# A change to a kernel

A Trainium2 kernel in Tile for eight cores. Each change is traced through the code before it is run; then its result is given, and at the end why.

## The inputs

From the reference program:

~~~python
D_MODEL = 1024
BATCH = 1
SEQ = 1024
DEPTH = 2
N_A = DEPTH // 2
N_B = DEPTH - N_A
N_HEADS = 16
HEAD_DIM = D_MODEL // N_HEADS
CONV_W = 31
FFN_DIM = 2816
FFN_CONV_W = 3
PLE_DIM = 256
Q_BLOCK = 128
LN_EPS = 1e-5
DN_ALPHA = (2.0 * DEPTH) ** 0.25
DN_BETA = (8.0 * DEPTH) ** -0.25
kernel_name = "yoco_conformer_stickbreaking_hybrid"
_drawn_inputs = setup_float32
def setup_float32(seed: int = 0) -> dict:
    key = jax.random.key(0)
    ks = jax.random.split(key, 32)
    D, F = D_MODEL, FFN_DIM
    def nrm(k, shape, scale):
        return jax.random.normal(k, shape, jnp.float32) * scale
    return {
        "x": nrm(ks[0], (BATCH, SEQ, D), 1.0),
        "p": nrm(ks[1], (DEPTH, BATCH, SEQ, PLE_DIM), 1.0),
        "a_pw1_w": nrm(ks[2], (N_A, D, 2 * D), D ** -0.5),
        "a_pw1_b": nrm(ks[3], (N_A, 2 * D), 0.02),
        "a_dw_w": nrm(ks[4], (N_A, CONV_W, D), CONV_W ** -0.5),
        "a_dw_b": nrm(ks[5], (N_A, D), 0.02),
        "a_ln_g": 1.0 + nrm(ks[6], (N_A, D), 0.02),
        "a_ln_b": nrm(ks[7], (N_A, D), 0.02),
        "a_pw2_w": nrm(ks[8], (N_A, D, D), D ** -0.5 * DN_BETA),
        "a_pw2_b": nrm(ks[9], (N_A, D), 0.02),
        "b_wq": nrm(ks[10], (N_B, D, D), D ** -0.5),
        "kv_wk": nrm(ks[11], (D, D), D ** -0.5),
        "kv_wv": nrm(ks[12], (D, D), D ** -0.5 * DN_BETA),
        "b_wo": nrm(ks[13], (N_B, D, D), D ** -0.5 * DN_BETA),
        "ln_mix_g": 1.0 + nrm(ks[14], (DEPTH, D), 0.02),
        "ln_mix_b": nrm(ks[15], (DEPTH, D), 0.02),
        "ffn_w_up": nrm(ks[16], (DEPTH, D, F), D ** -0.5),
        "ffn_w_gate": nrm(ks[17], (DEPTH, D, F), D ** -0.5),
        "ffn_conv_w": nrm(ks[18], (DEPTH, FFN_CONV_W, F), FFN_CONV_W ** -0.5),
        "ffn_conv_b": nrm(ks[19], (DEPTH, F), 0.02),
        "ffn_w_down": nrm(ks[20], (DEPTH, F, D), F ** -0.5 * DN_BETA),
        "ple_w_gate": nrm(ks[21], (DEPTH, D, D), D ** -0.5),
        "ple_w_proj": nrm(ks[22], (DEPTH, PLE_DIM, D), PLE_DIM ** -0.5 * DN_BETA),
        "ln_ffn_g": 1.0 + nrm(ks[23], (DEPTH, D), 0.02),
        "ln_ffn_b": nrm(ks[24], (DEPTH, D), 0.02),
    }
def setup_float32(seed=0):
    import zlib
    import numpy as np
    out = dict(_drawn_inputs(seed))
    spreads = {}
    factors = {'a_pw1_b': 8.0,
     'a_dw_b': 6.757,
     'a_ln_g': 62.629,
     'a_ln_b': 66.828,
     'a_pw2_b': 23.549,
     'ffn_conv_b': 8.0}
    for name, (base, spread) in spreads.items():
        noise = np.random.default_rng([zlib.crc32(name.encode()), seed]).standard_normal(out[name].shape)
        drawn = base * np.exp(spread * noise) if base else spread * noise
        out[name] = __import__('jax').numpy.asarray(drawn.astype(out[name].dtype))
    for name, factor in factors.items():
        out[name] = (out[name] * factor).astype(out[name].dtype)
    return out
def setup_inputs():
    return {k: jnp.asarray(v).astype(jnp.bfloat16) for k, v in setup_float32(0).items()}
~~~

## The kernel

This version passes the check below. Parts that the changes do not touch are left out, as marked.

~~~python
import numpy as np
import ml_dtypes
import concourse.bass as bass
from concourse import mybir
BF = mybir.dt.bfloat16
F32 = mybir.dt.float32
F16 = mybir.dt.float16
ACTF = mybir.ActivationFunctionType
OP = mybir.AluOpType
ALPHA = float((2.0 * 2) ** 0.25)
EPS = 1e-5
MASKV = -60000.0
# ... lines 13 to 29 left out
def _constants():
    i = np.arange(128)
    ident = np.eye(128)
# ... lines 33 to 43 left out
def kernel(tc, ins, outs):
    nc = tc.nc
    G8 = [list(range(8))]
# ... lines 47 to 50 left out
    pid_sp = nc.sync.partition_id()
    pid_pl = nc.gpsimd.partition_id()
# ... lines 53 to 59 left out
    ):
        def big(name):
            return PS.tile([128, 2, 512], F32, name=name, tag="big", bufs=3)
        def sm(name):
            return PS.tile([128, 512], F32, name=name, tag="sm", bufs=2)
# ... lines 65 to 67 left out
        def sync_dep(ins, on):
            tc.add_manual_dep(
                ins.ins, on.ins.name, mybir.DependencyInfo(mybir.DependencyClass.Sync, mybir.DependencyReason.DATA)
            )
        bulk = []
        def load(out_ap, in_ap, after=None):
            d = nc.sync.dma_start(out=out_ap, in_=in_ap)
            if after is not None:
                sync_dep(d, after)
            if len(bulk) >= 3:
                sync_dep(d, bulk[-3])
            bulk.append(d)
        def load_xtok(h, q):
# ... lines 81 to 84 left out
            o = h * 512 + q * 256
            nc.sync.dma_start(out=t[:], in_=ins["x"][0, o:o + 256, :].rearrange("(a p) d -> p a d", p=128))
            return t
        x_tok = {}
# ... lines 89 to 98 stand in the diff
        x_tok[0, 1] = load_xtok(0, 1)
        for s in (1, 0):
            nc.sync.dma_start(out=pw1[:, :, s, :], in_=pw1src[:, :, s, bass.ds(pid_sp * 128, 128)])
        x_tok[1, 0] = load_xtok(1, 0)
        x_tok[1, 1] = load_xtok(1, 1)
        ident = cb[:, 0, :]
# ... lines 105 to 109 left out
        meanf = cf[:, 128:256]
        neghalf = cf[:, 256:320]
        epsf = cf[:, 320:322]
        onesf = cf[:, 322:450]
# ... lines 114 to 130 stand in the diff
            psb = ps[:].bitcast(BF)
            nc.tensor.transpose(psb[:, 0:128], rows[:], ident)
            nc.vector.tensor_copy(vT[:, c0:c0 + n], psb[:, 0:n])
        vtrans(vrow, 0, 34)
# ... lines 135 to 145 left out
        PT = 24
        diag = U2.tile([128, PT, 128], BF, name="diag", offset=8192)
        for k in range(PT):
            nc.vector.tensor_scalar(diag[:, k, :], ident, vT[:, k:k + 1], None, OP.mult)
        HGO = 8192 + PT * 256
# ... lines 151 to 167 stand in the diff
            t = P.tile([128, 3, 512], BF, name=f"hsend{h}")
            nc.gpsimd.memset(t[96:128, 2, :], 0.0)
            hsend.append(t)
        vrow2 = P.tile([128, 128], BF, name="vrow2")
        nc.vector.memset(vrow2[:], 0.0)
        nc.gpsimd.dma_start(out=vrow2[24:32, :], in_=ins["a_ln_g"][0].rearrange("(k p) -> k p", p=128))
        nc.gpsimd.dma_start(out=vrow2[32:40, :], in_=ins["a_ln_b"][0].rearrange("(k p) -> k p", p=128))
        for m in range(3):
            r0 = m * 6
            nc.gpsimd.dma_start(
                out=vrow2[r0:r0 + 6, 0:MW[m]],
                in_=ins["ffn_conv_w"].rearrange("l k f -> (l k) f")[:, m * 128:m * 128 + MW[m]],
            )
            r1 = 18 + m * 2
            nc.gpsimd.dma_start(out=vrow2[r1:r1 + 2, 0:MW[m]], in_=ins["ffn_conv_b"][:, m * 128:m * 128 + MW[m]])
        def load_sq(name, src, tag, after=None):
            t = P.tile([128, 8, D], BF, name=name, tag=tag)
            v = src.rearrange("(k p) n -> p k n", p=128)
# ... lines 186 to 213 stand in the diff
        def load_ug(l, after=None):
            t = P.tile([128, 8, 2, FS], BF, name=f"wug{l}", tag="wug")
            for i, nm in enumerate(("ffn_w_gate", "ffn_w_up")):
                v = ins[nm][l].rearrange("(k p) f -> p k f", p=128)
# ... lines 218 to 228 stand in the diff
                t = U.tile([128, 3, D], BF, name=f"wd{l}_{R}", offset=R * 6144)
                base = R * FS
                load(
                    t[:, 0:2, :], ins["ffn_w_down"][l, base:base + 256, :].rearrange("(m p) n -> p m n", p=128),
                    after if R == rs[0] else None,
                )
# ... lines 235 to 247 stand in the diff
            t = P.tile([128, 512], F32, name=f"r0{h}", tag="r", bufs=2)
            nc.gpsimd.tensor_scalar(t[:], xres[h][:], ALPHA, None, OP.mult)
            nc.gpsimd.tensor_tensor(t[:], t[:], pw2b[:], OP.add)
            r0.append(t)
        convps = {}
        def conv_dve(h):
            acc = U2.tile([128, 512], F32, name=f"acc{h}", tag="acc", bufs=2, offset=0)
            for k in range(PT, TAPS):
                o = 512 * h + k + 2
                if k == PT:
                    nc.vector.tensor_scalar(acc[:], hg[:, o:o + 512], vT[:, k:k + 1], dwb, OP.mult, OP.add)
                else:
                    nc.vector.scalar_tensor_tensor(
# ... lines 261 to 276 stand in the diff
            for k in range(8):
                i = nc.tensor.matmul(pm[:, 0:64], meanw, src[:, k, :], start=(k == 0), stop=(k == 7))
                ev = ev or i
            for k in range(8):
# ... lines 281 to 286 stand in the diff
            nc.vector.tensor_copy(mu[:], pm[:, 0:64])
            pv = P.tile([64, 2], F32, name=f"cpv{h}", tag="cpv")
            nc.vector.tensor_copy(pv[:], pm[0:64, 64:66])
            v = P.tile([64, 1], F32, name=f"cvv{h}", tag="cvv")
            nc.vector.scalar_tensor_tensor(v[:], pv[:, 0:1], pv[:, 0:1], pv[:, 1:2], op0=OP.mult, op1=OP.subtract)
            vi = nc.vector.tensor_scalar(v[:], v[:], -1.0, EPS, OP.mult, OP.add)
            rs = P.tile([64, 1], F32, name=f"crs{h}", tag="crs")
            nc.gpsimd.tensor_tensor(rs[:], v[:], neghalf[0:64, 0:1], OP.pow)
            dg = P.tile([64, 64], F32, name=f"cdg{h}", tag="cdg")
# ... lines 296 to 302 stand in the diff
            for q in range(2):
                nc.vector.tensor_tensor(
                    xr[:, q * 4:q * 4 + 4], xc[:, q * 4:q * 4 + 4],
                    pm[:, 128:192].unsqueeze(1).to_broadcast([128, 4, 64]), OP.mult,
# ... lines 307 to 320 stand in the diff
            mv = P.tile([128, 2], F32, name=f"mv{nm}", tag="mv", bufs=2)
            nc.vector.bn_aggr(mv[:], st[:])
            yield
            pp = sm(f"pp{nm}")
            nc.tensor.matmul(pp[:, 0:2], onesf, epsf, start=True, stop=False)
            nc.tensor.matmul(pp[:, 0:2], pairf, mv[:], start=False, stop=True)
            pv = P.tile([128, 2], F32, name=f"pv{nm}", tag="pv", bufs=2)
            nc.vector.tensor_copy(pv[:], pp[:, 0:2])
            dm = P.tile([128, 1], F32, name=f"dm{nm}", tag="dm", bufs=2)
            nc.vector.tensor_tensor(dm[:], mv[:, 0:1], pv[:, 0:1], OP.subtract)
            v = P.tile([128, 1], F32, name=f"v{nm}", tag="v", bufs=2)
            vi = nc.vector.scalar_tensor_tensor(v[:], dm[:], dm[:], pv[:, 1:2], op0=OP.mult, op1=OP.add)
            rs = P.tile([128, 1], F32, name=f"rs{nm}", tag="rs", bufs=2)
            nc.gpsimd.tensor_tensor(rs[:], v[:], neghalf[:, 0:1], OP.pow)
            yg = P.tile([128, 512], F32, name=f"yg{nm}", tag="yg", bufs=2)
            with tc.issue_after(vi.ins):
                nc.vector.scalar_tensor_tensor(yg[:], y[:], pv[:, 0:1], bc[gname][:, l, :], op0=OP.subtract, op1=OP.mult)
            xo = P.tile([128, 512], BF, name=f"xo{nm}", tag="xo", bufs=4)
            for q in range(2):
                nc.vector.scalar_tensor_tensor(
                    xo[:, q * 256:q * 256 + 256], yg[:, q * 256:q * 256 + 256], rs[:],
                    bc[bname][:, l, q * 256:q * 256 + 256], op0=OP.mult, op1=OP.add,
                )
            xos[nm] = xo
            yield
        xos = {}
        def to_T(nm, xo, h):
            ps = sm(f"tr{nm}")
            psb = ps[:].bitcast(BF)[:, 0:512].rearrange("p (f a t) -> p f a t", f=4, a=2)
            for f in range(4):
                nc.tensor.transpose(psb[:, f].rearrange("p a t -> p (a t)"), xo[:, f * 128:(f + 1) * 128], ident)
            xt = P.tile([128, 8, 64], BF, name=f"xt{nm}", tag=f"xt{h}", bufs=2)
            dst = xt[:].rearrange("p (a f) t -> p f a t", a=2)
            nc.vector.tensor_copy(dst, psb)
            return xt
        def allgather(cc, sem, dst, src):
            inc = cc.remote_dma_broadcast_einops(dst[:], src[:], remote_sem=sem, repeat="R p k t -> S p k (R t)")
            cc.wait_inc(sem, inc, acquire=[dst[:]])
        def a2a(cc, sem, dst, src):
            inc = cc.remote_dma_broadcast_einops(
                dst[:], src[:], remote_sem=sem, rearrange="R p (S t) -> S p R t", sizes={"t": 64}
            )
            cc.wait_inc(sem, inc, acquire=[dst[:]])
# ... lines 364 to 375 stand in the diff
            nc.vector.tensor_scalar(t0[0:M], Gt[0:M, m, c0 - 2:c0 + 510], cw(l, 0, m), cbias(l, m), OP.mult, OP.add)
            t1 = U2.tile([128, 512], BF, name=f"t1_{l}{h}{m}", tag="t1", bufs=2, offset=6400 + 2048)
            nc.vector.scalar_tensor_tensor(
                t1[0:M], Gt[0:M, m, c0 - 1:c0 + 511], cw(l, 1, m), t0[0:M], op0=OP.mult, op1=OP.add
            )
            t2 = U2.tile([128, 512], BF, name=f"t2_{l}{h}{m}", tag="t2", bufs=2, offset=6400 + 4096)
            nc.vector.scalar_tensor_tensor(
                t2[0:M], Gt[0:M, m, c0:c0 + 512], cw(l, 2, m), t1[0:M], op0=OP.mult, op1=OP.add
            )
# ... lines 385 to 391 stand in the diff
            return Gt
        def a2a_h(cc, sem, HT, h):
            inc = cc.remote_dma_broadcast_einops(
                HT[:].rearrange("p r m t -> p (r m) t"), hsend[h][:], remote_sem=sem,
                rearrange="R p m (S t) -> S p (R m) t", sizes={"t": 64},
            )
            cc.wait_inc(sem, inc, acquire=[HT[:]])
        pT = P.tile([128, 2, 2, 128], BF, name="pT")
        def make_pT():
            for l in range(2):
                ps = sm(f"pT{l}")
                psb = ps[:].bitcast(BF)[:, 0:256].rearrange("p (k t) -> p k t", k=2)
                for k in range(2):
                    nc.tensor.transpose(psb[:, k, :], ptok[:, l, k * 128:(k + 1) * 128], ident)
                nc.vector.tensor_copy(pT[:, l], psb)
        def ple_r(l, h, xt, xo, plg, plp):
# ... lines 408 to 430 stand in the diff
                        nc.tensor.matmul(
# ... lines 432 to 493 stand in the diff
            wo = load_sq("wo", ins["b_wo"][0], "wsq")
        HT = [P.tile([128, 8, 3, 64], BF, name=f"HT0{h}", tag=f"HT{h}") for h in range(2)]
# ... lines 496 to 523 stand in the diff
                t = U.tile(shape, dt, name=name, offset=uo[0])
                uo[0] += (n + 63) // 64 * 64
                return t
            QT = ut([128, 1024], BF, "QT")
            KT = ut([128, 1024], BF, "KT")
# ... lines 529 to 533 left out
            WB0 = WB + 8 * 2048
            def qk(h):
                ps = big(f"qk{h}")
# ... lines 537 to 547 stand in the diff
                    for k in range(8):
                        nc.tensor.matmul(
# ... lines 550 to 569 stand in the diff
                S = [None]
                def z_step(J):
                    c0 = max(0, 128 * J - 512 * h)
                    z = big(f"z{h}{J}")
                    for e in range(2):
                        nc.tensor.matmul(
                            z[:, e, c0:512], KT[e * 64:e * 64 + 64, J * 128:(J + 1) * 128],
                            QT[e * 64:e * 64 + 64, 512 * h + c0:512 * h + 512], start=True, stop=False,
                            skip_group_check=True,
                        )
                    if 128 * J >= 512 * h:
                        for e in range(2):
                            nc.tensor.matmul(z[:, e, c0:c0 + 128], ident, maskt, start=False, stop=False, skip_group_check=True)
# ... lines 583 to 585 left out
                def n_step(J):
                    c0 = max(0, 128 * J - 512 * h)
# ... lines 588 to 590 left out
                    z, sp = zs[J], sps[J]
                    Sp = S[0]
                    for e in range(2):
                        nc.tensor.matmul(z[:, e, c0:512], negl, sp[:, e, c0:512], start=False, stop=Sp is None, skip_group_check=True)
                    if Sp is not None:
                        for e in range(2):
                            nc.tensor.matmul(z[:, e, cs:512], negone, Sp[:, e, cs:512], start=False, stop=True, skip_group_check=True)
                    if J > 0:
                        Sn = U.tile([128, 2, 512], BF, name=f"S{h}{J}", tag="S", bufs=2, offset=SB)
                        if Sp is None:
                            nc.vector.tensor_copy(Sn[:, :, c0:512], sp[:, :, c0:512])
                        else:
                            if diagb:
# ... lines 604 to 618 stand in the diff
                        z_step(J - 2)
                    late()
                    yield
            at = {}
            def attn_av(h):
                nj = 4 * (h + 1)
                av = sm(f"av{h}")
# ... lines 626 to 632 stand in the diff
                            start=(J == 0), stop=(J == nj - 1), skip_group_check=True,
                        )
                    yield
# ... lines 636 to 691 stand in the diff
            s = cc.sems
            def finish(h):
                inc = cc.remote_dma_broadcast_einops(OUT[h][:], xo[h][:], remote_sem=s[2 + h], repeat="R p f -> S p R f")
                cc.wait_inc(s[2 + h], inc, acquire=[OUT[h][:]])
                for nh in range(2):
                    nc.sync.dma_start(
# ... lines 698 to 722 stand in the diff
~~~

## The check

Each version is built for the chip and then run in the instruction-level simulator with its race detector on. The run must end, and the outputs must be finite and agree with the reference within bounds. A version can fail by a data race, a semaphore race, a deadlock, NaN or inf, wrong values, a read of memory that it has not written, or a refusal by the build. The simulator fills memory that was never written with NaN and refuses most reads of bytes that still belong to an earlier tile. Tile gives a tile its slot at its first write; tiles of one tag take their slots in the order in which the code first writes them, while other ready work may be reordered; a deadlock over slots is found when the kernel is built.

## Change 1, to the kernel above

~~~diff
--- before.py
+++ after.py
@@ -89,10 +89,10 @@
         x_tok[0, 0] = load_xtok(0, 0)
         vrow = P.tile([128, 128], BF, name="vrow")
         nc.vector.memset(vrow[:], 0.0)
-        nc.sync.dma_start(out=vrow[0:31, :], in_=ins["a_dw_w"][0])
-        nc.sync.dma_start(out=vrow[31:32, :], in_=ins["a_dw_b"][:, :])
-        nc.sync.dma_start(
-            out=vrow[32:34, :], in_=ins["a_pw1_b"][0].rearrange("(s n) -> s n", s=2)[:, bass.ds(pid_sp * 128, 128)]
+        nc.scalar.dma_start(out=vrow[0:31, :], in_=ins["a_dw_w"][0])
+        nc.scalar.dma_start(out=vrow[31:32, :], in_=ins["a_dw_b"][:, :])
+        nc.gpsimd.dma_start(
+            out=vrow[32:34, :], in_=ins["a_pw1_b"][0].rearrange("(s n) -> s n", s=2)[:, bass.ds(pid_pl * 128, 128)]
         )
         pw1 = U.tile([128, 8, 2, 128], BF, name="pw1", offset=36864)
         pw1src = ins["a_pw1_w"][0].rearrange("(k p) (s n) -> p k s n", p=128, s=2)
@@ -114,17 +114,23 @@
         x0T = []
         def load_xT(h):
             xT = P.tile([128, 8, 512], BF, name=f"x0T{h}", tag=f"XA{h}")
+            last = []
             for q in range(2):
                 ps = big(f"xtr{h}{q}")
-                psb = ps[:].bitcast(BF).rearrange("p a b -> p (a b)").rearrange("p (a k t) -> p k a t", a=2, k=8)
-                for a in range(2):
-                    for k in range(8):
-                        nc.tensor.transpose(psb[:, k, a, :], x_tok[h, q][:, a, k * 128:(k + 1) * 128], ident)
-                dst = xT[:, :, q * 256:(q + 1) * 256].rearrange("p k (a t) -> p k a t", a=2)
-                nc.vector.tensor_copy(dst[:, :, 0, :], psb[:, :, 0, :])
-                nc.scalar.copy(dst[:, :, 1, :], psb[:, :, 1, :])
+                psb = ps[:].bitcast(BF).rearrange("p b n -> p (b n)").rearrange("p (g k a t) -> p g k a t", g=2, k=4, a=2)
+                dst = xT[:, :, q * 256:(q + 1) * 256].rearrange("p (g k) (a t) -> p g k a t", g=2, a=2)
+                for g in range(2):
+                    for k in range(4):
+                        kk = g * 4 + k
+                        for a in range(2):
+                            nc.tensor.transpose(psb[:, g, k, a, :], x_tok[h, q][:, a, kk * 128:(kk + 1) * 128], ident)
+                    if g == 0:
+                        last.append(nc.vector.tensor_copy(dst[:, g], psb[:, g]))
+                    else:
+                        nc.scalar.copy(dst[:, g], psb[:, g])
             x0T.append(xT)
-        load_xT(0)
+            return last[-1]
+        ev_x0 = load_xT(0)
         vT = P.tile([128, 80], F32, name="vT")
         def vtrans(rows, c0, n):
             ps = sm(f"vps{c0}")
@@ -151,17 +157,26 @@
         hg = U2.tile([128, 32 + 1024], BF, name="hg", offset=HGO)
         nc.vector.memset(hg[:, 0:32], 0.0)
         SGO = HGO + 2112
+        def run(gen, n=None):
+            while n is None or n > 0:
+                if next(gen, done) is done:
+                    return
+                if n is not None:
+                    n -= 1
+        done = object()
         def glu(h):
             ps = big(f"glu{h}")
             for s in (1, 0):
                 for k in range(8):
                     nc.tensor.matmul(ps[:, s, :], pw1[:, k, s, :], x0T[h][:, k, :], start=(k == 0), stop=(k == 7))
+                    if k == 3 or (s == 1 and k == 7):
+                        yield
             sg = U2.tile([128, 512], BF, name=f"sg{h}", tag="sg", offset=SGO)
             nc.scalar.activation(sg[:], ps[:, 1, :], ACTF.Sigmoid, bias=bg)
             nc.vector.scalar_tensor_tensor(
                 hg[:, 32 + 512 * h:32 + 512 * h + 512], ps[:, 0, :], ba, sg[:], op0=OP.add, op1=OP.mult
             )
-        glu(0)
+        run(glu(0))
         load_xT(1)
         hsend = []
         for h in range(2):
@@ -186,28 +201,31 @@
             for q in range(4):
                 load(t[:, 2 * q:2 * q + 2, :], v[:, 2 * q:2 * q + 2, :], after if q == 0 else None)
             return t
-        pw2 = load_sq("pw2", ins["a_pw2_w"][0], "wsq")
         nc.sync.dma_start(out=cb[:, 1:5, :].rearrange("p a b -> p (a b)"), in_=cb_d[:, 128:640])
         nc.sync.dma_start(out=cf[:], in_=cf_d[:, :])
+        pw2 = load_sq("pw2", ins["a_pw2_w"][0], "wsq")
+        plg = load_sq("plg0", ins["ple_w_gate"][0], "plg")
         pw2b = U.tile([128, 512], BF, name="pw2b", offset=30720)
         for nh in range(2):
-            nc.sync.dma_start(
+            d = nc.gpsimd.dma_start(
                 out=pw2b[nh * 64:nh * 64 + 64, :], in_=ins["a_pw2_b"][0, nh * 512:nh * 512 + 512].partition_broadcast(64)
             )
+            if nh == 0:
+                sync_dep(d, ev_x0)
         xres = []
         for h in range(2):
             t = U.tile([128, 512], BF, name=f"xres{h}", offset=31744 + 1024 * h)
             for nh in range(2):
-                nc.sync.dma_start(
+                nc.gpsimd.dma_start(
                     out=t[nh * 64:nh * 64 + 64, :],
-                    in_=ins["x"][0, bass.ds(pid_sp * 64 + h * 512, 64), nh * 512:nh * 512 + 512],
+                    in_=ins["x"][0, bass.ds(pid_pl * 64 + h * 512, 64), nh * 512:nh * 512 + 512],
                 )
             xres.append(t)
         bc = {}
-        def load_bc(nm):
+        def load_bc(nm, eng=None):
             t = P.tile([128, 2, 512], BF, name=f"bc_{nm}")
             for nh in range(2):
-                nc.sync.dma_start(
+                (eng or nc.sync).dma_start(
                     out=t[nh * 64:nh * 64 + 64], in_=ins[nm][:, nh * 512:nh * 512 + 512].partition_broadcast(64)
                 )
             bc[nm] = t
@@ -218,11 +236,10 @@
                 for q in range(2):
                     load(t[:, 4 * q:4 * q + 4, i, :], v[:, 4 * q:4 * q + 4, :], after if i + q == 0 else None)
             return t
-        def load_ple(l, after=None):
-            g = load_sq(f"plg{l}", ins["ple_w_gate"][l], "plg", after)
+        def load_plp(l):
             pj = P.tile([128, 2, D], BF, name=f"plp{l}", tag="plp")
             load(pj[:], ins["ple_w_proj"][l].rearrange("(k p) n -> p k n", p=128))
-            return g, pj
+            return pj
         def load_wd(l, rs, after=None):
             ts = []
             for R in rs:
@@ -235,13 +252,13 @@
                 load(t[0:96, 2, :], ins["ffn_w_down"][l, base + 256:base + FS, :])
                 ts.append(t)
             return ts
-        load_bc("ln_mix_g")
-        load_bc("ln_mix_b")
+        load_bc("ln_mix_g", nc.gpsimd)
+        load_bc("ln_mix_b", nc.gpsimd)
         ptok = U.tile([128, 2, 256], BF, name="ptok", offset=33792)
         for h in range(2):
-            nc.sync.dma_start(
+            nc.gpsimd.dma_start(
                 out=ptok[h * 64:h * 64 + 64],
-                in_=ins["p"][:, 0, bass.ds(pid_sp * 64 + h * 512, 64), :].rearrange("l t f -> t l f"),
+                in_=ins["p"][:, 0, bass.ds(pid_pl * 64 + h * 512, 64), :].rearrange("l t f -> t l f"),
             )
         r0 = []
         for h in range(2):
@@ -261,16 +278,17 @@
                         acc[:], hg[:, o:o + 512], vT[:, k:k + 1], acc[:], op0=OP.mult, op1=OP.add
                     )
             return acc
-        def conv_pe(h, k0, k1):
-            if k0 == 0:
-                convps[h] = sm(f"dw{h}")
-            for k in range(k0, k1):
+        def conv_pe(h):
+            convps[h] = sm(f"dw{h}")
+            for k in range(PT):
                 o = 512 * h + k + 2
                 nc.tensor.matmul(convps[h][:], diag[:, k, :], hg[:, o:o + 512], start=(k == 0), stop=(k == PT - 1))
+                yield
         def conv_fin(h, acc):
             hc = P.tile([128, 512], BF, name=f"hc{h}", tag=f"asend{h}")
             nc.vector.tensor_tensor(hc[:], acc[:], convps[h][:], OP.add)
             return hc
+        evs, sls = {}, {}
         def cln_stats(h, src):
             pm = sm(f"cm{h}")
             ev = None
@@ -281,6 +299,8 @@
                 nc.tensor.matmul(pm[0:64, 64:65], src[:, k, :], meanw[:, 0:1], start=(k == 0), stop=(k == 7), skip_group_check=True)
             sq = U.tile([128, 8, 64], F32, name=f"csq{h}", tag="csq", offset=46080)
             nc.scalar.activation(sq[:], src[:], ACTF.Square)
+            evs["cln", h] = ev
+            yield
             for k in range(8):
                 nc.tensor.matmul(pm[0:64, 65:66], sq[:, k, :], meanf[:, 0:1], start=(k == 0), stop=(k == 7), skip_group_check=True)
             mu = P.tile([128, 64], F32, name=f"cmu{h}", tag="cmu")
@@ -296,7 +316,7 @@
             nc.vector.tensor_scalar(dg[:], ident[0:64, 0:64], rs[:], None, OP.mult)
             xc = U.tile([128, 8, 64], BF, name=f"cxc{h}", tag="cxc", bufs=2, offset=40960)
             nc.vector.tensor_tensor(xc[:], src[:], mu[:].unsqueeze(1).to_broadcast([128, 8, 64]), OP.subtract)
-            yield ev
+            yield
             nc.tensor.matmul(pm[:, 128:192], onesf[0:64, :], dg[:], start=True, stop=True, skip_group_check=True)
             xr = U.tile([128, 8, 64], BF, name=f"cxr{h}", tag="cxr", bufs=1, offset=43008)
             sl = U.tile([128, 8, 64], BF, name=f"csl{h}", tag="csl", bufs=2, offset=44032)
@@ -307,14 +327,16 @@
                 )
             for k in range(8):
                 nc.scalar.activation(sl[:, k, :], xr[:, k, :], ACTF.Silu, scale=lngT[:, k:k + 1], bias=lnbT[:, k:k + 1])
-            yield sl
-        def tok_mm(ps, lhs, rhs, nk, start=True, stop=True):
+            sls[h] = sl
+            yield
+        def tok_mm(ps, lhs, rhs, nk):
             for k in range(nk):
                 for nh in range(2):
                     nc.tensor.matmul(
                         ps[nh * 64:nh * 64 + 64, :], lhs(k), rhs(k)[:, nh * 512:nh * 512 + 512],
-                        start=(start and k == 0), stop=(stop and k == nk - 1), skip_group_check=True,
+                        start=(k == 0), stop=(k == nk - 1), skip_group_check=True,
                     )
+                yield
         def tok_ln(nm, l, y, gname, bname):
             st = P.tile([128, 6], F32, name=f"st{nm}", tag="st", bufs=2)
             nc.vector.bn_stats(st[:], y[:])
@@ -364,12 +386,14 @@
         def ffn_m(l, h, m, XT, wug, Gt):
             M = MW[m]
             ps = big(f"ug{l}{h}{m}")
-            ev = None
             for s in range(2):
                 for k in range(8):
-                    ev = nc.tensor.matmul(
+                    i = nc.tensor.matmul(
                         ps[0:M, s, :], wug[:, k, s, m * 128:m * 128 + M], XT[:, k, :], start=(k == 0), stop=(k == 7)
                     )
+                    evs["col", l, h, m] = i
+                    if k == 3 or (k == 7 and s == 0):
+                        yield
             c0 = 2 + 512 * h
             nc.scalar.copy(Gt[0:M, m, c0:c0 + 512], ps[0:M, 0, :])
             t0 = U2.tile([128, 512], BF, name=f"t0_{l}{h}{m}", tag="t0", bufs=2, offset=6400)
@@ -385,7 +409,10 @@
             s_ = U2.tile([128, 512], BF, name=f"s_{l}{h}{m}", tag="s_", bufs=2, offset=6400 + 6144)
             nc.scalar.activation(s_[0:M], t2[0:M], ACTF.Silu)
             nc.vector.tensor_tensor(hsend[h][0:M, m, :], s_[0:M], ps[0:M, 1, :], OP.mult)
-            return ev
+            yield
+        def col(l, h, XT, wug, Gt):
+            for m in range(3):
+                yield from ffn_m(l, h, m, XT, wug, Gt)
         def make_G(l):
             Gt = U2.tile([128, 3, 1028], BF, name=f"G{l}", offset=0)
             nc.vector.memset(Gt[:, :, 0:2], 0.0)
@@ -408,23 +435,18 @@
             xa = P.tile([128, 512], F32, name=f"xa{l}{h}", tag="xa", bufs=2)
             nc.gpsimd.tensor_scalar(xa[:], xo[:], ALPHA, None, OP.mult)
             ps = big(f"ple{l}{h}")
-            tok_mm(ps[:, 1, :], lambda k: pT[:, l, k, h * 64:h * 64 + 64], lambda k: plp[:, k, :], 2)
-            tok_mm(ps[:, 0, :], lambda k: xt[:, k, :], lambda k: plg[:, k, :], 3, stop=False)
-            yield
-            tok_mm(ps[:, 0, :], lambda k: xt[:, k + 3, :], lambda k: plg[:, k + 3, :], 5, start=False)
+            yield from tok_mm(ps[:, 1, :], lambda k: pT[:, l, k, h * 64:h * 64 + 64], lambda k: plp[:, k, :], 2)
+            yield from tok_mm(ps[:, 0, :], lambda k: xt[:, k, :], lambda k: plg[:, k, :], 8)
             th = P.tile([128, 512], F32, name=f"th{l}{h}", tag="th")
             nc.scalar.activation(th[:], ps[:, 0, :], ACTF.Tanh, scale=0.5)
             nc.vector.scalar_tensor_tensor(th[:], th[:], 1.0, ps[:, 1, :], op0=OP.add, op1=OP.mult)
             rr = P.tile([128, 512], F32, name=f"r{l}{h}", tag="r", bufs=2)
             nc.vector.scalar_tensor_tensor(rr[:], th[:], 0.5, xa[:], op0=OP.mult, op1=OP.add)
             r[h] = rr
-            yield
         dnps = {}
-        def down_mm(l, h, HT, wd, R0, R1):
-            if R0 == 0:
-                dnps[h] = big(f"dn{l}{h}")
-            ps = dnps[h]
-            for R in range(R0, R1):
+        def down(l, h, HT, wd):
+            ps = big(f"dn{l}{h}")
+            for R in range(8):
                 for m in range(3):
                     M = MW[m]
                     for nh in range(2):
@@ -432,62 +454,86 @@
                             ps[nh * 64:nh * 64 + 64, 0, :], HT[0:M, R, m, :], wd[R][0:M, m, nh * 512:nh * 512 + 512],
                             start=(R == 0 and m == 0), stop=(R == 7 and m == 2), skip_group_check=True,
                         )
-        def add_res(nm, r, ps):
-            y = P.tile([128, 512], F32, name=f"y{nm}", tag="y", bufs=2)
-            nc.vector.tensor_tensor(y[:], r[:], ps[:, 0, :], OP.add)
-            return y
-        def mix_out(l, h, lhs, w, resid):
+                yield
+            nm = "bd"[l] + str(h)
+            add_res(nm, r[h], ps, h)
+            ln[h] = tok_ln(nm, l, y[h], "ln_ffn_g", "ln_ffn_b")
+            next(ln[h])
+        def add_res(nm, r, ps, h):
+            t = P.tile([128, 512], F32, name=f"y{nm}", tag="y", bufs=2)
+            nc.vector.tensor_tensor(t[:], r[:], ps[:, 0, :], OP.add)
+            y[h] = t
+        def mix(l, h, lhs, w, resid):
             ps = big(f"mx{l}{h}")
-            tok_mm(ps[:, 0, :], lhs, lambda k: w[:, k, :], 8)
-            return add_res(f"m{l}{h}", resid, ps)
+            yield from tok_mm(ps[:, 0, :], lhs, lambda k: w[:, k, :], 8)
+            nm = "ac"[l] + str(h)
+            add_res(nm, resid[:], ps, h)
+            ln[h] = tok_ln(nm, l, y[h], "ln_mix_g", "ln_mix_b")
+            next(ln[h])
+        def fin_ln(nm, h):
+            next(ln[h])
+            xo[h] = xos[nm]
+        def gather(nm, h, sem, dst):
+            xT[h] = to_T(nm, xo[h], h)
+            allgather(cc, sem, dst, xT[h])
         xT, xo, r, ln, y = {}, {}, {}, {}, {}
         C1 = [P.tile([128, 8, 64], BF, name=f"C1{h}", tag=f"C{h}") for h in range(2)]
         X1 = [P.tile([128, 8, 512], BF, name=f"X1{h}", tag=f"XB{h}") for h in range(2)]
         with tc.collective(replica_groups=G8, shared_outs=[t[:] for t in C1 + X1], sems=4) as cc:
             s = cc.sems
             acc = conv_dve(0)
-            conv_pe(0, 0, PT)
+            run(conv_pe(0))
             hc = conv_fin(0, acc)
             a2a(cc, s[0], C1[0], hc)
-            glu(1)
-            vtrans(vrow2, 34, 40)
-            acc = conv_dve(1)
-            conv_pe(1, 0, 6)
+            g = glu(1)
+            run(g, 3)
             gc = cln_stats(0, C1[0])
-            ev = next(gc)
-            plg, plp = load_ple(0, after=ev)
-            conv_pe(1, 6, 18)
-            sl0 = next(gc)
-            conv_pe(1, 18, PT)
-            hc = conv_fin(1, acc)
-            a2a(cc, s[1], C1[1], hc)
-            y[0] = mix_out(0, 0, lambda k: sl0[:, k, :], pw2, r0[0])
-            ln[0] = tok_ln("a0", 0, y[0], "ln_mix_g", "ln_mix_b")
-            next(ln[0])
-            make_pT()
-            gc = cln_stats(1, C1[1])
-            ev = next(gc)
-            wug = load_ug(0, after=ev)
+            next(gc)
+            plp = load_plp(0)
+            wug = load_ug(0, after=evs["cln", 0])
             load_bc("ln_ffn_g")
             load_bc("ln_ffn_b")
-            next(ln[0])
-            xo[0] = xos["a0"]
-            sl1 = next(gc)
-            xT[0] = to_T("a0", xo[0], 0)
-            allgather(cc, s[2], X1[0], xT[0])
-            y[1] = mix_out(0, 1, lambda k: sl1[:, k, :], pw2, r0[1])
-            ln[1] = tok_ln("a1", 0, y[1], "ln_mix_g", "ln_mix_b")
-            next(ln[1])
-            gp = ple_r(0, 0, xT[0], xo[0], plg, plp)
-            next(gp)
-            next(ln[1])
-            xo[1] = xos["a1"]
-            next(gp)
+            run(g)
+            next(gc)
+            vtrans(vrow2, 34, 40)
+            g = conv_pe(1)
+            next(g)
+            acc = conv_dve(1)
+            run(g, 1)
+            next(gc)
+            gm = mix(0, 0, lambda k: sls[0][:, k, :], pw2, r0[0])
+            for _ in range(8):
+                run(g, 1)
+                run(gm, 1)
+            run(gm)
+            run(g, 5)
+            fin_ln("a0", 0)
+            run(g)
+            hc = conv_fin(1, acc)
+            make_pT()
+            gather("a0", 0, s[2], X1[0])
+            a2a(cc, s[1], C1[1], hc)
+            run(ple_r(0, 0, xT[0], xo[0], plg, plp))
             Gt = make_G(0)
-            ev = ffn_m(0, 0, 0, X1[0], wug, Gt)
-            xT[1] = to_T("a1", xo[1], 1)
-            allgather(cc, s[3], X1[1], xT[1])
-            wd = load_wd(0, range(8), after=ev)
+            g = col(0, 0, X1[0], wug, Gt)
+            run(g, 1)
+            gc = cln_stats(1, C1[1])
+            next(gc)
+            run(g, 1)
+            next(gc)
+            run(g, 2)
+            next(gc)
+            gm = mix(0, 1, lambda k: sls[1][:, k, :], pw2, r0[1])
+            run(gm, 1)
+            for _ in range(3):
+                run(g, 1)
+                run(gm, 3)
+            run(gm)
+            run(g, 2)
+            fin_ln("a1", 1)
+            run(g, 2)
+            gather("a1", 1, s[3], X1[1])
+            wd = load_wd(0, range(8), after=evs["cln", 1])
             wqkv = P.tile([128, 8, 3, 128], BF, name="wqkv")
             for i, src in enumerate((ins["b_wq"][0], ins["kv_wk"], ins["kv_wv"])):
                 load(wqkv[:, :, i, :], src.rearrange("(k p) n -> p k n", p=128))
@@ -496,28 +542,19 @@
         X2 = [P.tile([128, 8, 512], BF, name=f"X2{h}", tag=f"XA{h}") for h in range(2)]
         with tc.collective(replica_groups=G8, shared_outs=[t[:] for t in HT + X2], sems=4) as cc:
             s = cc.sems
-            ffn_m(0, 0, 1, X1[0], wug, Gt)
-            ffn_m(0, 0, 2, X1[0], wug, Gt)
+            run(g)
             a2a_h(cc, s[0], HT[0], 0)
-            for m in range(3):
-                ffn_m(0, 1, m, X1[1], wug, Gt)
+            run(col(0, 1, X1[1], wug, Gt))
             a2a_h(cc, s[1], HT[1], 1)
-            down_mm(0, 0, HT[0], wd, 0, 8)
-            y[0] = add_res("b0", r[0], dnps[0])
-            ln[0] = tok_ln("b0", 0, y[0], "ln_ffn_g", "ln_ffn_b")
-            next(ln[0])
-            gp = ple_r(0, 1, xT[1], xo[1], plg, plp)
-            next(gp)
-            next(ln[0])
-            xo[0] = xos["b0"]
-            next(gp)
-            down_mm(0, 1, HT[1], wd, 0, 2)
-            xT[0] = to_T("b0", xo[0], 0)
-            allgather(cc, s[2], X2[0], xT[0])
-            down_mm(0, 1, HT[1], wd, 2, 8)
-            y[1] = add_res("b1", r[1], dnps[1])
-            ln[1] = tok_ln("b1", 0, y[1], "ln_ffn_g", "ln_ffn_b")
-            next(ln[1])
+            run(down(0, 0, HT[0], wd))
+            g = ple_r(0, 1, xT[1], xo[1], plg, plp)
+            run(g, 6)
+            fin_ln("b0", 0)
+            run(g)
+            g = down(0, 1, HT[1], wd)
+            run(g, 2)
+            gather("b0", 0, s[2], X2[0])
+            run(g)
             uo = [0]
             def ut(shape, dt, name):
                 n = int(np.prod(shape[1:])) * mybir.dt.size(dt)
@@ -537,11 +574,12 @@
                 for i in range(2):
                     for k in range(8):
                         nc.tensor.matmul(ps[:, i, :], wqkv[:, k, i, :], X2[h][:, k, :], start=(k == 0), stop=(k == 7))
-                    if i == 0:
-                        nc.vector.tensor_scalar(QT[:, 512 * h:512 * h + 512], ps[:, 0, :], 0.125, None, OP.mult)
-                    else:
-                        nc.vector.tensor_copy(KT[:, 512 * h:512 * h + 512], ps[:, 1, :])
-                    yield
+                        if k % 4 == 3 and (i, k) != (1, 7):
+                            if k == 7:
+                                nc.vector.tensor_scalar(QT[:, 512 * h:512 * h + 512], ps[:, 0, :], 0.125, None, OP.mult)
+                            yield
+                nc.vector.tensor_copy(KT[:, 512 * h:512 * h + 512], ps[:, 1, :])
+                yield
             def vv(h):
                 ps = sm(f"v{h}")
                 for j in range(4):
@@ -550,20 +588,10 @@
                             ps[:, j * 128:(j + 1) * 128], X2[h][:, k, j * 128:(j + 1) * 128], wqkv[:, k, 2, :],
                             start=(k == 0), stop=(k == 7),
                         )
+                    if j < 3:
+                        yield
                 nc.vector.tensor_copy(V[:, 4 * h:4 * h + 4, :].rearrange("p a b -> p (a b)"), ps[:])
-            g0 = qk(0)
-            next(g0)
-            next(ln[1])
-            xo[1] = xos["b1"]
-            next(g0)
-            vv(0)
-            xT[1] = to_T("b1", xo[1], 1)
-            allgather(cc, s[3], X2[1], xT[1])
-        C2 = [P.tile([128, 8, 64], BF, name=f"C2{h}", tag=f"C{h}") for h in range(2)]
-        X3 = [P.tile([128, 8, 512], BF, name=f"X3{h}", tag=f"XB{h}") for h in range(2)]
-        Ws = {}
-        with tc.collective(replica_groups=G8, shared_outs=[t[:] for t in C2 + X3], sems=4) as cc:
-            s = cc.sems
+            Ws = {}
             def attn_sp(h):
                 nj = 4 * (h + 1)
                 zs, sps = {}, {}
@@ -604,15 +632,19 @@
                                 nc.vector.tensor_copy(Sn[:, :, c0:cs], sp[:, :, c0:cs])
                             nc.vector.tensor_tensor(Sn[:, :, cs:512], Sp[:, :, cs:512], sp[:, :, cs:512], OP.add)
                         S[0] = Sn
+                    if J < 2:
+                        Ws[h, J] = z[:, :, c0:512]
+                        return lambda: None
                     if h == 0:
                         W = U.tile([128, 2, N], F16, name=f"W{h}{J}", offset=WB0 + 512 * (3 - J) * (4 - J) // 2)
                     else:
                         W = U.tile([128, 2, N], F16, name=f"W{h}{J}", offset=WB + J * 2048)
                     nc.vector.tensor_copy(W[:, 0, :], z[:, 0, c0:512])
-                    Ws[h, J] = W
+                    Ws[h, J] = W[:]
                     return lambda: nc.scalar.copy(W[:, 1, :], z[:, 1, c0:512])
                 z_step(nj - 1)
                 z_step(nj - 2)
+                yield
                 for J in range(nj - 1, -1, -1):
                     late = n_step(J)
                     if J >= 2:
@@ -626,7 +658,7 @@
                 for J in range(nj):
                     c0 = max(0, 128 * J - 512 * h)
                     a = U.tile([128, 2, 512], BF, name=f"a{h}{J}", tag="a", bufs=3, offset=AB)
-                    nc.scalar.activation(a[:, :, c0:512], Ws[h, J][:], ACTF.Exp)
+                    nc.scalar.activation(a[:, :, c0:512], Ws[h, J], ACTF.Exp)
                     for e in range(2):
                         nc.tensor.matmul(
                             av[e * 64:e * 64 + 64, c0:512], V[:, J, e * 64:e * 64 + 64], a[:, e, c0:512],
@@ -636,56 +668,74 @@
                 o = P.tile([128, 512], BF, name=f"at{h}", tag=f"asend{h}")
                 nc.vector.tensor_copy(o[:], av[:])
                 at[h] = o
-            def drain(g, n=None):
-                i = 0
-                for _ in g:
-                    i += 1
-                    if i == n:
-                        break
             def mix1(h):
                 xa = P.tile([128, 512], F32, name=f"xm{h}", tag="xa", bufs=2)
                 nc.gpsimd.tensor_scalar(xa[:], xo[h][:], ALPHA, None, OP.mult)
-                y[h] = mix_out(1, h, lambda k: C2[h][:, k, :], wo, xa)
-                ln[h] = tok_ln(f"c{h}", 1, y[h], "ln_mix_g", "ln_mix_b")
-                next(ln[h])
-            drain(attn_sp(0))
-            g1 = qk(1)
-            next(g1)
-            next(g1)
-            drain(attn_av(0))
+                return mix(1, h, lambda k: C2[h][:, k, :], wo, xa)
+            g = qk(0)
+            run(g, 2)
+            fin_ln("b1", 1)
+            run(g)
+            gs = attn_sp(0)
+            gv = vv(0)
+            next(gs)
+            run(gv, 1)
+            gather("b1", 1, s[3], X2[1])
+        C2 = [P.tile([128, 8, 64], BF, name=f"C2{h}", tag=f"C{h}") for h in range(2)]
+        X3 = [P.tile([128, 8, 512], BF, name=f"X3{h}", tag=f"XB{h}") for h in range(2)]
+        with tc.collective(replica_groups=G8, shared_outs=[t[:] for t in C2 + X3], sems=4) as cc:
+            s = cc.sems
+            run(gv, 1)
+            next(gs)
+            run(gv, 1)
+            next(gs)
+            run(gv)
+            run(gs)
+            g = qk(1)
+            run(g, 2)
+            ga = attn_av(0)
+            run(ga, 2)
+            run(g, 1)
+            run(ga)
             a2a(cc, s[0], C2[0], at[0])
-            vv(1)
-            ev = nc.vector.tensor_copy(P.tile([128, 1], F32, name="mark")[:], QT[:, 1023:1024])
-            wug = load_ug(1, after=ev)
-            plg, plp = load_ple(1)
+            run(g)
+            wug = load_ug(1)
+            plg = load_sq("plg1", ins["ple_w_gate"][1], "plg")
+            plp = load_plp(1)
             gs = attn_sp(1)
-            drain(gs, 2)
-            mix1(0)
-            drain(gs, 1)
-            next(ln[0])
-            xo[0] = xos["c0"]
-            drain(gs, 2)
-            xT[0] = to_T("c0", xo[0], 0)
-            allgather(cc, s[2], X3[0], xT[0])
-            drain(gs)
+            gv = vv(1)
+            next(gs)
+            for _ in range(4):
+                run(gv, 1)
+                next(gs)
+            gm = mix1(0)
+            run(gm, 4)
+            next(gs)
+            run(gm)
+            next(gs)
+            fin_ln("c0", 0)
+            run(gs)
+            gather("c0", 0, s[2], X3[0])
             ga = attn_av(1)
-            drain(ga, 3)
             gp = ple_r(1, 0, xT[0], xo[0], plg, plp)
-            next(gp)
-            drain(ga, 2)
-            next(gp)
-            drain(ga)
+            for _ in range(4):
+                run(ga, 1)
+                run(gp, 3)
+            Gt = make_G(1)
+            g = col(1, 0, X3[0], wug, Gt)
+            run(ga)
             a2a(cc, s[1], C2[1], at[1])
             wd = load_wd(1, range(8))
-            Gt = make_G(1)
-            ffn_m(1, 0, 0, X3[0], wug, Gt)
-            mix1(1)
-            ffn_m(1, 0, 1, X3[0], wug, Gt)
-            next(ln[1])
-            xo[1] = xos["c1"]
-            ffn_m(1, 0, 2, X3[0], wug, Gt)
-            xT[1] = to_T("c1", xo[1], 1)
-            allgather(cc, s[3], X3[1], xT[1])
+            run(g, 3)
+            gm = mix1(1)
+            for _ in range(4):
+                run(gm, 2)
+                run(g, 1)
+            run(gm)
+            run(g, 1)
+            fin_ln("c1", 1)
+            run(g, 2)
+            gather("c1", 1, s[3], X3[1])
         HT = [P.tile([128, 8, 3, 64], BF, name=f"HT1{h}", tag=f"HT{h}") for h in range(2)]
         OUT = [P.tile([128, 8, 512], BF, name=f"OUT{h}", tag=f"XA{h}") for h in range(2)]
         with tc.collective(replica_groups=G8, shared_outs=[t[:] for t in HT + OUT], sems=4) as cc:
@@ -698,25 +748,16 @@
                         out=out[0, h * 512:(h + 1) * 512, nh * 512:(nh + 1) * 512].rearrange("(r t) f -> t r f", t=64),
                         in_=OUT[h][nh * 64:nh * 64 + 64],
                     )
+            run(g)
             a2a_h(cc, s[0], HT[0], 0)
-            gp = ple_r(1, 1, xT[1], xo[1], plg, plp)
-            next(gp)
-            next(gp)
-            for m in range(3):
-                ffn_m(1, 1, m, X3[1], wug, Gt)
+            run(ple_r(1, 1, xT[1], xo[1], plg, plp))
+            run(col(1, 1, X3[1], wug, Gt))
             a2a_h(cc, s[1], HT[1], 1)
-            down_mm(1, 0, HT[0], wd, 0, 8)
-            y[0] = add_res("d0", r[0], dnps[0])
-            ln[0] = tok_ln("d0", 1, y[0], "ln_ffn_g", "ln_ffn_b")
-            next(ln[0])
-            down_mm(1, 1, HT[1], wd, 0, 2)
-            next(ln[0])
-            xo[0] = xos["d0"]
+            run(down(1, 0, HT[0], wd))
+            g = down(1, 1, HT[1], wd)
+            run(g, 2)
+            fin_ln("d0", 0)
             finish(0)
-            down_mm(1, 1, HT[1], wd, 2, 8)
-            y[1] = add_res("d1", r[1], dnps[1])
-            ln[1] = tok_ln("d1", 1, y[1], "ln_ffn_g", "ln_ffn_b")
-            next(ln[1])
-            next(ln[1])
-            xo[1] = xos["d1"]
+            run(g)
+            fin_ln("d1", 1)
             finish(1)
~~~

### Trace

1. Hunks in order.
- `vrow` DMAs move to the ACT and Pool queues (`pid_pl`).
- `load_xT` groups PSUM by bank `g` and returns `ev_x0`.
- `run`/`done` appear, and `glu` becomes a generator.
- `pw2` and `plg` load early; `pw2b`, `xres`, two `bc` tiles and `ptok` move to Pool.
- `load_ple` becomes `load_plp`.
- `conv_pe`, `cln_stats`, `tok_mm`, `ffn_m`/`col`, `ple_r`, `down` and `mix` yield more often.
- `add_res`, `fin_ln` and `gather` store into dicts.
- The first collective sends in the order s[0], s[2], s[1], s[3].
- `qk` and `vv` yield more; `attn_sp(0)` starts in the second collective; for `J < 2` the scores stay in PSUM tag "big" (3 slots of 2 banks).
- Collectives three and four are re-interleaved.

2. `load_xT`. A "big" tile is 4096 bytes, or 2048 bf16 as (g 2, k 4, a 2, t 128). Each g is 1024 bf16 = 2048 bytes, one bank. For g=1, k=3, a=1 the source is `x_tok[h, q][:, 1, 896:1024]`, and the target `dst[:, 1]` at k=3 is feature block 7, tokens 128 to 255 of the quarter. The mapping is right. Every transpose fills 128 contiguous bf16, so each pair is an aligned word as the Trainium skill's PSUM page requires. VectorE reads bank 0 and ScalarE bank 1, where previously they also had separate banks.

3. Queues. Do the moved DMAs read the wrong core's slice? The Pool DMAs use `pid_pl`, made by `nc.gpsimd.partition_id()`. ScalarE DMAs carry no register. `sync_dep(d, ev_x0)` puts Pool behind a VectorE copy that needs only `x_tok[0, *]`, `ident` and PE, none of which waits for later Pool work. `r0` reads `xres` and `pw2b` after those DMAs in the code, so Tile gives the dependence.

4. Generator counts, first collective. `glu` yields 3 times (s=1 k=3, s=1 k=7, s=0 k=3); `run(g, 3)` then `run(g)` finishes `hg[:, 544:1056]` before `conv_pe(1)` reads it. `conv_pe(1)`: 1 + 1 + 8 + 5 = 15 of 24, and `run(g)` ends it before `conv_fin(1, acc)`. `cln_stats` has three yields and three `next` each; `sls[h] = sl` precedes the third, and the lambda over `sls[0]` is evaluated later. `vtrans(vrow2, 34, 40)` writes `lngT`'s source before the third stage reads it. `evs["cln", 0]` is set before the first yield, ahead of `load_ug`. `mix` runs past its 8 yields at `run(gm)`, so `ln[0]` exists for `fin_ln("a0", 0)`, whose `next` reaches `xos[nm] = xo`.

5. Tag "sm", two slots, first collective: dw0, cm0, vps34, dw1, ppa0, pT0, pT1, tra0, cm1, ppa1, tra1. At dw1, cm0 is live and vps34 ends with a VectorE copy, so a slot comes free. ppa0 takes cm0's slot, whose last read is the `xr` multiply, emitted before. dw1 ends at `conv_fin`. Nothing here holds two slots while needing a third.

6. Does `col(0, 0)` overwrite convolution data? `make_G(0)` lies at U2 0 to 6168, over `acc`; t1, t2 and s_ reach 14592, over `diag` (8192 to 14336) and the head of `hg`. `conv_fin(1, acc)` and the end of `conv_pe(1)` are written earlier, so these are releases Tile can satisfy. `col` yields 4 per m, 12 in all: the first collective uses 4 + 3 + 2 + 2 = 11, and `run(g)` in the second finishes m=2 before `a2a_h` reads `hsend[0]`.

7. U reuse. `load_wd(0, range(8), ...)` covers 0 to 49152, over `csq`, `csl`, `ptok`, `xres`. `make_pT`, both `mix(0, *)` and `r0` come earlier. `ut` tiles come after `run(g)` has ended `down(0, 1)`. `load_wd(1, ...)` comes after `run(ga)`, so W, S and a are done. Tag "r": r00 takes r0[0]'s slot after `mix(0, 0)`, while r0[1] waits for `mix(0, 1)`; two slots suffice.

8. Collectives. The order s[0], s[2], s[1], s[3] is the same on every core, and the s[2] gather depends on s[0] only. X2 reuses XA after `glu(1)`; X3 reuses XB after `col(0, 1)`; OUT reuses XA after `qk(1)` and `vv(1)`; C2 follows `cln_stats(1)`. The remaining `vv(0)` reads of X2[0] in the third collective are of a buffer not reassigned until the fourth.

9. Scores held in PSUM, h=0. "big" order: qk0, z3, z2, z1, z0, qk1. z0 needs z3's slot, freed by its W copies. After `run(gs)`, z1 and z0 are held and z2 is released, so qk1 gets its slot. `run(ga, 2)` reads z0 and z1 by Exp. `z[:, :, c0:512]` is [128, 2, 512-c0], matching `a[:, :, c0:512]`; ScalarE may read fp32 PSUM, and the value is more exact than the F16 copy. All accumulation ends in `n_step` before the read.

10. h=1, the tight point. After four `next(gs)`, z3 and z2 are live; `run(gm, 4)` opens mx10: three of three slots. The next step emits `n_step(3)`, `z_step(1)`, then `late()`. Does z1 wait for ever? z1 needs z3 released, and z3's last reader is the `late()` copy, written after z1. That copy depends on `n_step(3)`'s matmuls, not on z1, and z1's activation cannot be ready before z1. Ready work may be reordered, so ScalarE copies first and z1 gets the slot. Then `run(gm)` ends mx10 with `add_res`, and z0 takes that slot. No cycle.

11. Afterwards z1, z0 and ple10 are live; the first two `run(ga, 1)` free the z tiles. 12 steps of `gp` exceed its 10 yields, so `r[0]` is set. ug100 and mx11 then need two slots. `vv(1)`, with three yields, ends in the four-trip loop, before `attn_av(1)`.

12. Names. `load_ple`, `mix_out`, `down_mm` and `drain` have no printed use left. `resid[:]` and `r[:]` slice an AP twice, which is legal. `Ws[h, J] = W[:]` matches the dropped `[:]`. `down` reads `r[h]` after `ple_r` has set it: for h=1 in the fourth collective, `run(ple_r(1, 1, ...))` comes before.

13. No fault was found. The riskiest access is z1's first write while z3, z2 and mx10 fill the slots; it is closed by `return lambda: nc.scalar.copy(W[:, 1, :], z[:, 1, c0:512])`, which needs nothing from z1. The remaining doubt is a build-time slot deadlock there. The forecast is that the version passes.

Verdict before the run: it passes the check (chance of passing: 81 in 100).

### Result

The version deadlocked.

~~~text
concourse.bass_interp.DeadlockException: Deadlock detected!
Tile wd1_0_1495 (needed by I-1496, InstDMACopy from kernel.py::74) is waiting for a slot of tag 'offset=0 bytes=6144 bufs=1 align_bytes=32' of pool 'U' (bufs=1); live tiles on the bytes of that tag's free slots: KT_1037, QT_1036, V_1038.
Tile z11_1359 (needed by I-1360, InstMatmult from kernel.py::603) is waiting for a slot of tag 'big' of pool 'PS' (bufs=3); all of that tag's slots are held by mx10_1342, z12_1334, z13_1310.
If the tiles on a line above must be live at the same time, raise bufs= for their tag or give some of them another tag.
If tiles on the same bytes must be live at the same time, give one of them other bytes, for example with offset= or a larger ring window.
Core 0, ins I-1361, InstMatmult from kernel.py::603 deadlocked waiting for instruction I-1360, InstMatmult from kernel.py::603 to start in instruction I-1361
Core 0, ins I-1363, InstActivation from kernel.py::612 deadlocked waiting for instruction I-1360, InstMatmult from kernel.py::603 to complete in instruction I-1363
Core 0, ins I-1363, InstActivation from kernel.py::612 deadlocked waiting for instruction I-1361, InstMatmult from kernel.py::603 to complete in instruction I-1363
Core 0, ins I-1364, InstTensorCopy from kernel.py::644 deadlocked waiting for instruction I-1363, InstActivation from kernel.py::612 to start in instruction I-1364
Core 0, ins I-1365, InstMatmult from kernel.py::335 deadlocked waiting for instruction I-1361, InstMatmult from kernel.py::603 to start in instruction I-1365
Core 0, ins I-1366, InstMatmult from kernel.py::335 deadlocked waiting for instruction I-1365, InstMatmult from kernel.py::335 to start in instruction I-1366
Core 0, ins I-1367, InstMatmult from kernel.py::335 deadlocked waiting for instruction I-1365, InstMatmult from kernel.py::335 to start in instruction I-1367
Core 0, ins I-1368, InstMatmult from kernel.py::335 deadlocked waiting for instruction I-1366, InstMatmult fro
~~~

## Trying a fix

`z11` finds all three "big" slots held by `mx10`, `z12` and `z13`. `run(gm, 4)` opens `mx10` and leaves it half done; the following `next(gs)` emits `n_step(3)`, `z_step(1)`, then `late()`. The last reader of `z13` is that late ScalarE copy, I-1364 at line 644. The message shows it queued behind activation I-1363, which waits for matmuls I-1360 and I-1361 of `z11`: a cycle. The rest of `mx10`, from I-1365, queues on TensorE behind I-1361, so it cannot free a slot either. `wd1_0` only waits for attention to release `KT`, `QT` and `V`. The message is cut at I-1368. The repair must put the copy of `z13` ahead of work that needs `z11`. Doing so in `attn_sp` keeps the interleaved `mx10`, which finishing it early would lose.

~~~diff
--- before.py
+++ after.py
@@ -648,7 +648,7 @@
                 for J in range(nj - 1, -1, -1):
                     late = n_step(J)
+                    late()
                     if J >= 2:
                         z_step(J - 2)
-                    late()
                     yield
             at = {}
~~~

Both copies of `z13` now precede `z11` and depend only on `n_step(3)`, so `z11` takes the slot of `z13`. `run(gm)` then frees the slot of `mx10`, and `z10` needs only that or the slot of `z12`. Afterwards `z11`, `z10` and `ple10` make three, and Exp frees the first two. For h=0 the order is equally safe. The main risk is a race or a further deadlock that this one hid, since the later interleaving has not yet run. Chance of passing: 82 in 100.

The patched version passed the check.

The run confirms that the moved `late()` removes the slot cycle, and the later interleaving passes too; the patched version was not run on a chip. The patch cures the fault for the check. It gives up the order in which the activation of `z_step(J - 2)` precedes the copy, at each `J >= 2` of both halves, where J=3 of h=1 was the fault. The word "must" in the try was too strong: by the code, ending `mx10` before that `next(gs)` would also free a slot for `z11`, though that was not run.

## Why change 1 failed

The message shows that the copy I-1364 stayed behind the activation I-1363, which is written before it on the same engine, although no data links them. Waiting for a slot deadlocks when every holder's release is queued behind work that needs that slot, as here. Before the change `mix1(0)` ran to its `add_res` between `drain(gs, 2)` and `drain(gs, 1)`, so the late copy could stand after `z_step(J - 2)`.

On a chip. The build stops while the instructions are being ordered, so no program exists and nothing reaches a chip.

The trace in hindsight. Step 10 reached the exact place, listed the three holders, and closed it with "Ready work may be reordered, so ScalarE copies first and z1 gets the slot." That took the copy as free to move ahead of the activation, which the message refutes. Step 13 then relied on the copy needing nothing from z1, although `late()` is called after `z_step(J - 2)`.

Step 10 also says four `next(gs)`; z3 and z2 are the live pair only after five. Steps 9 and 11 stand: in step 9 the `late()` of z3 is written before z0's first write.

To carry over. When a PSUM user is split into steps and interleaved with another user of the same tag, list the live tiles at each first write and look for one holder whose remaining uses do not wait, by data or by their place on an engine, for the new tile. A last reader already written earlier is the plain way to get this; do not count on the scheduler to move a later copy ahead of blocked work on its engine.
